# A change to a kernel

A Trainium2 kernel in raw Bass. Each change is traced through the code before it is run; then its result is given, and at the end why.

## The inputs

From the reference program:

~~~python
D_MODEL = 1024
BATCH = 1
SEQ = 1024
DEPTH = 2
DEC_BATCH = 8
DEC_SEQ = 1
PAST_LEN = 2048
PAGE_SIZE = 128
N_MIXERS = 2
HEAD_DIM = 64
RWKV_HEADS = D_MODEL // HEAD_DIM
DECAY_LORA = 64
AAA_LORA = 64
GATE_LORA = 128
N_MIX_VEC = 6
ATT_HEADS = D_MODEL // HEAD_DIM
KV_HEADS = 4
GROUP = ATT_HEADS // KV_HEADS
WINDOW = 128
ATT_BLOCK = 128
ROPE_DIM = HEAD_DIM // 4
ROPE_THETA = 500000.0
D_FF = 4 * D_MODEL
N_RWKV = (DEPTH + N_MIXERS - 1) // N_MIXERS
N_ATTN = DEPTH // N_MIXERS
NORM_EPS = 1e-6
LNX_EPS = 64e-5
N_ADA = 6
kernel_name = 'rwkv7_swa_sink_hybrid_decode_step'
~~~

The reference program's inputs, by name, type and shape:

~~~text
x_prompt: float32 [1, 1024, 1024]
x_sample: float32 [8, 1, 1024]
c_prompt: float32 [1, 1024]
c_sample: float32 [8, 1024]
state_wkv: float32 [1, 8, 16, 64, 64]
state_shift: float32 [1, 8, 1024]
cache_k: float32 [1, 8, 128, 4, 64]
cache_v: float32 [1, 8, 128, 4, 64]
norm1_g: float32 [2, 1024]
norm2_g: float32 [2, 1024]
ada_w: float32 [2, 1024, 6144]
ada_b: float32 [2, 6144]
mlp_up: float32 [2, 1024, 4096]
mlp_down: float32 [2, 4096, 1024]
final_g: float32 [1024]
rw_mix: float32 [1, 6, 1024]
rw_wr: float32 [1, 1024, 1024]
rw_wk: float32 [1, 1024, 1024]
rw_wv: float32 [1, 1024, 1024]
rw_wo: float32 [1, 1024, 1024]
rw_w0: float32 [1, 1024]
rw_w1: float32 [1, 1024, 64]
rw_w2: float32 [1, 64, 1024]
rw_a0: float32 [1, 1024]
rw_a1: float32 [1, 1024, 64]
rw_a2: float32 [1, 64, 1024]
rw_g1: float32 [1, 1024, 128]
rw_g2: float32 [1, 128, 1024]
rw_kk: float32 [1, 1024]
rw_ka: float32 [1, 1024]
rw_rk: float32 [1, 16, 64]
rw_lnx_g: float32 [1, 1024]
rw_lnx_b: float32 [1, 1024]
at_wqkv: float32 [1, 1024, 1536]
at_bqkv: float32 [1, 1536]
at_wo: float32 [1, 1024, 1024]
at_sink: float32 [1, 16]
~~~

## The kernel

This version passes the check below. Parts that the changes do not touch are left out, as marked.

~~~python
from contextlib import ExitStack, contextmanager
import numpy as np
import concourse.bass as bass
from concourse import mybir
F32 = mybir.dt.float32
F32R = mybir.dt.float32r
ALU = mybir.AluOpType
ACT = mybir.ActivationFunctionType
AX = mybir.AxisListType.X
D = 1024
DB = D // 128
SEQ = 1024
DEC = 8
# ... lines 14 to 17 left out
HD = 64
HEADS = D // HD
C = 64
NCH = SEQ // C
# ... lines 22 to 101 left out
def build(nc, io):
    with ExitStack() as root:
        net = Net()
        net.nc, net.io = nc, io
        def sb(name, shape, dt=F32):
            return root.enter_context(nc.sbuf_tensor(name, shape, dt))
# ... lines 108 to 119 left out
        net.sM = scratch("scr_M", [NCH, DB, 128, C])
        net.sT = scratch("scr_T", [NCH, DB, 128, C])
# ... lines 122 to 125 left out
        with ExitStack() as rwkv:
            net.sprev = rwkv.enter_context(nc.sbuf_tensor("sprev", [128, DB, DEC], F32))
            net.pend = rwkv.enter_context(nc.sbuf_tensor("pend", [128, DB, NCH], F32))
# ... lines 129 to 157 left out
        with ExitStack() as ops:
            operands(net, ops, "at", False)
            with ExitStack() as heads:
                def hb(name, shape):
                    return heads.enter_context(nc.sbuf_tensor(name, shape, F32))
                net.Q = hb("Q", [128, DB, TOK])
# ... lines 164 to 250 left out
        def sb(name, shape, dt=F32):
            return ctx.enter_context(nc.sbuf_tensor(name, shape, dt))
# ... lines 253 to 266 left out
        s_dv = sem("s_dv")
# ... lines 268 to 358 left out
class Norm:
    def __init__(self, net, ctx, tag, gain, shift, keep=None, split=True, sq=None, rs=None, ps=None):
# ... lines 361 to 367 left out
        self.s_mean, self.s_root, self.s_rs = sem("mean"), sem("root"), sem("rs")
        self.s_xn, self.s_h, self.s_hi, self.s_lo = sem("xn"), sem("h"), sem("hi"), sem("lo")
        self.s_smp, self.s_dv = sem("smp"), sem("dv")
# ... lines 371 to 377 left out
    def act(self, act):
        net = self.net
        for b in range(DB):
            if b >= 2:
                act.wait_ge(self.s_used, b - 1)
            act.activation(self.sq[:, b % 2, :], net.X[:, b, :], ACT.Square).then_inc(self.s_sq, 1)
# ... lines 384 to 396 left out
    def dve(self, dve):
# ... lines 398 to 401 left out
        dve.reciprocal(self.rs[:], self.rs[:]).then_inc(self.s_rs, 1)
# ... lines 403 to 465 left out
    def multiply_by_block(self, pe, p, s, cols, lo, used, before=None):
# ... lines 467 to 496 left out
def stage_mlp(net, layer):
# ... lines 498 to 501 left out
    with ExitStack() as ctx:
        def sb(name, shape, dt=F32):
            return ctx.enter_context(nc.sbuf_tensor(f"mlp{layer}_{name}", shape, dt))
# ... lines 505 to 509 left out
        smp = sb("smp", [128, DEC])
        pan = Panels(net, ctx, f"mlp{layer}p")
        s_relu, s_sqr, s_gh, s_gl, s_smp = sem("relu"), sem("sqr"), sem("gh"), sem("gl"), sem("smp")
# ... lines 513 to 555 left out
        def _(dve):
# ... lines 557 to 561 left out
            with dve.Fori(0, FF_GROUPS) as g:
# ... lines 563 to 570 left out
                with dve.Fori(0, DB // 2) as j:
                    for s in range(2):
                        add_gated(dve, net, pan, g * GP + DB + j * 2 + s, j * 2 + s, gate, smp[:], s_added, s_smp, g * DB + j * 2 + s)
# ... lines 574 to 693 left out
        def sb(name, shape, dt=F32):
            return ctx.enter_context(nc.sbuf_tensor(f"lora_{name}", shape, dt))
# ... lines 696 to 703 left out
        s_w2, s_in, s_ps, s_out, s_dv, s_ready = sem("w2"), sem("inner"), sem("ps"), sem("out"), sem("dv"), sem("ready")
# ... lines 705 to 794 left out
        def sb(name, shape, dt=F32):
            return ctx.enter_context(nc.sbuf_tensor(f"r_{name}", shape, dt))
# ... lines 797 to 852 left out
def stage_k(net):
    nc, io = net.nc, net.io
    with ExitStack() as ctx:
        def sb(name, shape, dt=F32):
            return ctx.enter_context(nc.sbuf_tensor(f"k_{name}", shape, dt))
# ... lines 858 to 864 left out
        M = sb("M", [128, NCH, C])
        pM = ctx.enter_context(nc.psum_tensor("k_pM", [128, NCH, C], F32))
# ... lines 867 to 870 left out
        s_m, s_out, s_bq, s_dv = sem("max"), sem("out"), sem("bonus"), sem("dv")
# ... lines 872 to 895 left out
        def _(pe):
# ... lines 897 to 905 left out
            def systems(b, s):
                for c in range(NCH):
# ... lines 908 to 911 left out
            def squares(b):
                pe.wait_ge(s_bsev, b + 1)
                for n in range(NT):
                    pe.wait_ge(s_sq, b * NT + n + 1)
                    ins = pe.matmul(ps[:, n, 0:TT], headsum, sq[:, n * TT:(n + 1) * TT], start=True, stop=True)
                ins.then_inc(s_ss, 1)
            def body(b, s, i):
# ... lines 919 to 922 left out
                squares(b)
# ... lines 924 to 932 left out
        def _(act):
# ... lines 934 to 943 left out
            def body(b, s, i):
# ... lines 945 to 947 left out
                for n in range(NT):
                    t = slice(n * TT, (n + 1) * TT)
                    act.activation(sq[:, t], pan.acc[:, n, 0:TT], ACT.Square, scale=col("rw_kk", b)).then_inc(s_sq, 1)
# ... lines 951 to 979 left out
        def _(dve):
# ... lines 981 to 997 left out
            lt = net.const[:, at:at + C].unsqueeze(1).to_broadcast([128, NCH, C])
# ... lines 999 to 1036 left out
def stage_v(net):
    nc, io = net.nc, net.io
    with ExitStack() as ctx:
        def sb(name, shape, dt=F32):
            return ctx.enter_context(nc.sbuf_tensor(f"v_{name}", shape, dt))
# ... lines 1042 to 1058 left out
        half = NCH // 2
# ... lines 1060 to 1210 left out
class Samples:
    ROWS = HD // NCH
# ... lines 1213 to 1216 left out
        def sb(name, shape):
            return ctx.enter_context(nc.sbuf_tensor(f"step_{name}", shape, F32))
        sem = lambda name: net.semaphore(f"step_{name}")
        self.cols = sb("cols", [128, 4, DB, DEC])
        self.rows = sb("rows", [DEC, 5, D])
        self.vec = sb("vec", [128, 6, HD])
        self.S = sb("S", [128, HD, HD])
        self.t1, self.t2, self.t3 = (sb(n, [128, self.ROWS, HD]) for n in ("t1", "t2", "t3"))
        self.sa, self.y = sb("sa", [128, self.ROWS]), sb("y", [128, HD])
        self.s_in, self.s_S, self.s_t, self.s_tev = sem("in"), sem("S"), sem("t"), sem("tev")
        self.s_rows, self.s_vec, self.s_dv, self.s_out = sem("rows"), sem("vec"), sem("dv"), sem("out")
    def load(self, sp):
        net = self.net
        for i, src in enumerate((net.sAt, net.sRt, net.sBt, net.sKt)):
            sp.dma_start(self.cols[:, i], src[:, :, SEQ:TOK].rearrange("b p t -> p b t")).then_inc(self.s_in, 16)
        sp.dma_start(self.S[:], net.io["state_wkv"][0].rearrange("s h i j -> (s h) i j")).then_inc(self.s_S, 16)
        sp.dma_start(self.vec[:, 5, :], net.sV[SEQ:TOK].rearrange("s (h d) -> (s h) d", d=HD)).then_inc(self.s_vec, 16)
    def turn(self, pe, banks):
        pe.wait_ge(self.s_in, 64)
        for n in range(10):
            i, h = n // 2, n % 2
            if n >= 2:
                pe.wait_ge(self.s_tev, n - 1)
            for q in range(4):
                src = self.cols[:, i, 4 * h + q, :] if i < 4 else self.net.Ps[:, 4 * h + q, :]
                ins = pe.transpose(banks[n % 2][0:DEC, q, :], src, c_(self.net, "ident"))
            ins.then_inc(self.s_t, 1)
        pe.wait_ge(self.s_tev, 10)
    def spread(self, act, banks):
        for n in range(10):
            act.wait_ge(self.s_t, n + 1)
            act.activation(self.rows[:, n // 2, (n % 2) * 512:(n % 2) * 512 + 512].rearrange("s (q c) -> s q c", q=4), banks[n % 2][0:DEC], ACT.Copy).then_inc(self.s_tev, 1)
        act.wait_ge(self.s_tev, 10)
        act.dma_start(self.net.sSmp.rearrange("i s c -> s i c"), self.rows[:]).then_inc(self.s_rows, 16)
        act.wait_ge(self.s_rows, 16)
        for i in range(5):
            act.dma_start(self.vec[:, i, :], self.net.sSmp[i].rearrange("s (h d) -> (s h) d", d=HD)).then_inc(self.s_vec, 16)
    def step(self, dve, c, part):
        At, Rt, Bt, Kt, P, V = (self.vec[:, i, :] for i in range(6))
        shape = [128, self.ROWS, HD]
        along_j = lambda x: x.unsqueeze(1).to_broadcast(shape)
        along_i = lambda x: x.unsqueeze(2).to_broadcast(shape)
        rows = bass.ds(c * self.ROWS, self.ROWS)
        S, t1, t2, t3, sa, y = self.S[:, rows, :], self.t1[:], self.t2[:], self.t3[:], self.sa[:], self.y[:, rows]
        work = [
            lambda: dve.tensor_tensor(t1, S, along_j(At), ALU.mult),
            lambda: dve.tensor_tensor(t3, along_i(V[:, rows]), along_j(Kt), ALU.mult),
            lambda: dve.tensor_reduce(sa, t1, AX, ALU.add),
            lambda: dve.tensor_tensor(S, S, t3, ALU.add),
            lambda: dve.tensor_tensor(t2, along_i(sa), along_j(Bt), ALU.mult),
            lambda: dve.tensor_tensor(S, S, t2, ALU.add),
            lambda: dve.tensor_tensor(t1, S, along_j(Rt), ALU.mult),
            lambda: dve.tensor_reduce(y, t1, AX, ALU.add),
            lambda: dve.tensor_tensor(S, S, along_j(P), ALU.mult),
        ]
        assert len(work) == self.LINKS
        reads_last = (0, 2, 3, 4, 5, 6, 7, 8)
        for n in range(3 * part, 3 * part + 3):
            if n in reads_last:
                dve.wait_ge(self.s_dv, c * self.LINKS + n + 1)
            work[n]().then_inc(self.s_dv, 1)
    def store(self, sp):
        sp.wait_ge(self.s_dv, NCH * self.LINKS + 1)
        sp.dma_start(self.net.io["out_wkv_sample"][0].rearrange("s h i j -> (s h) i j"), self.S[:]).then_inc(self.s_out, 16)
        sp.dma_start(self.net.sY.rearrange("s (h d) -> (s h) d", d=HD), self.y[:]).then_inc(self.s_out, 16)
        sp.wait_ge(self.s_out, 32)
def stage_scan(net):
    nc, io = net.nc, net.io
    Q = DB // 2
    BODY = 4
    with ExitStack() as ctx:
        def sb(name, shape, dt=F32):
            return ctx.enter_context(nc.sbuf_tensor(f"c_{name}", shape, dt))
        def sem(name):
            return net.semaphore(f"c_{name}")
        ARI = sb("ARI", [128, 2, DB, 3, 2, C])
        BK = sb("BK", [128, 2, 2, 2, DB, 128])
        Z = sb("Z", [128, 2, 2, DB, C])
        V = sb("V", [128, 2, 2, DB, 128])
        G = sb("G", [128, 2, DB, 5, C])
        S, U, SA = sb("S", [128, DB, 128]), sb("U", [128, DB, 128]), sb("SA", [128, DB, 128])
        Sd = sb("Sd", [128, DB, 128])
# ... lines 1299 to 1305 stand in the diff
        pK = ctx.enter_context(nc.psum_tensor("c_pK", [128, 2, 512], F32))
        smp = Samples(net, ctx)
        s_zero, s_zero2, s_ld = sem("zero"), sem("zero2"), [sem("ld0"), sem("ld1")]
        s_U, s_SA, s_D, s_Y, s_G, s_Gev = sem("U"), sem("SA"), sem("D"), sem("Y"), sem("G"), sem("Gev")
        s_Ua, s_Ud, s_Sa, s_Sd, s_S = sem("Ua"), sem("Ud"), sem("Sa"), sem("Sd"), sem("S")
        s_dec, s_dS, s_eye = sem("dec"), sem("dS"), sem("eye")
        s_ym, s_yc, s_ysq, s_yv, s_yr, s_yi, s_yn = sem("ym"), sem("yc"), sem("ysq"), sem("yv"), sem("yr"), sem("yi"), sem("yn")
        s_yT, s_yTe, s_ydv, s_yz = sem("yT"), sem("yTe"), sem("ydv"), sem("yz")
        s_Yev, s_yst = sem("Yev"), [sem("yst0"), sem("yst1")]
        s_T, s_Tev, s_out = sem("T"), sem("Tev"), sem("out")
        ident = c_(net, "ident")
        lt_at, le_at = CONST_AT["lt"], CONST_AT["le"]
        maskK = net.const[:, lt_at:lt_at + 192].unsqueeze(1).unsqueeze(1).to_broadcast([128, 2, 2, 192])
        maskB = net.const[:, le_at:le_at + 128].unsqueeze(1).to_broadcast([128, 4, 128])
        LOADS = 15
        Y0 = 3
        block = ctx.enter_context(nc.Block())
        def chunks(eng, work):
            with eng.Fori(0, NCH // BODY - 1) as i:
                for k in range(BODY):
                    work(i * BODY + k, k, i, False)
            for k in range(BODY):
                work(NCH - BODY + k, k, NCH // BODY - 1, k == BODY - 1)
        heads = lambda y: y.rearrange("p q (a d) -> p (q a) d", a=2)
        each = lambda x: x.unsqueeze(2).to_broadcast([128, Q * 2, HD])
        @block.sync
        def _(sp):
            smp.load(sp)
            sp.wait_ge(s_zero, 4)
            sp.wait_ge(s_zero2, 2)
            with sp.Fori(0, NCH // BODY) as i:
                for s in range(2):
                    two = i * 2 + s
                    sp.wait_ge(s_Y, two * 2 + 1)
                    t = bass.ds(two * 2 * C, 2 * C)
                    for n, src in enumerate((net.sAt, net.sRt)):
                        sp.dma_start(ARI[:, s, :, n].rearrange("p b c t -> p b (c t)"), src[:, :, t].rearrange("b p t -> p b t")).then_inc(s_ld[s], 16)
                    for n, src in enumerate((net.sBt, net.sKt)):
                        for h in range(2):
                            r = slice(64 * h, 64 * h + 64)
                            for c in range(2):
                                sp.dma_start(BK[r, s, c, n, :, r], src[:, r, bass.ds(two * 2 * C + c * C, C)].rearrange("b p t -> p b t")).then_inc(s_ld[s], 16)
                    for c in range(2):
                        rows = net.sV[bass.ds(two * 2 * C + c * C, C)].rearrange("t (b h d) -> h t b d", h=2, d=HD)
                        for h in range(2):
                            r = slice(64 * h, 64 * h + 64)
                            sp.dma_start(V[r, s, c, :, r], rows[h]).then_inc(s_ld[s], 16)
                    sp.dma_start(Z[:, s].rearrange("p c b t -> p (c b) t"), net.sT[bass.ds(two * 2, 2)].rearrange("c b p t -> p (c b) t")).then_inc(s_ld[s], 16)
            smp.store(sp)
        @block.gpsimd
        def _(pool):
            pool.memset(BK[:, 1], 0.0).then_inc(s_zero2, 1)
            pool.memset(V[:], 0.0).then_inc(s_zero2, 1)
            pool.wait_ge(s_eye, 2)
            def work(c, k, i, last):
                s, cc = k // 2, k % 2
                decay = net.pend[:, :, bass.ds(c, 1)]
                pool.wait_ge(s_S, c + 1)
                pool.wait_ge(s_D, c + 1)
                if not last:
                    diagonal(c + 1, (k + 1) % BODY)
# ... lines 1367 to 1378 stand in the diff
                                   net.pend[:, :, bass.ds(c, 1)].to_broadcast([128, DB, C]), ALU.mult).then_inc(s_dec, 1)
            diagonal(0, 0)
            chunks(pool, work)
            for k in range(Y_LAG):
                normalise(NCH + k, k)
        @block.tensor
        def _(pe):
            def mm(out, b, lhsT, rhs, start, stop):
                h = b % 2
                return pe.matmul(out[64 * h:64 * h + 64, b // 2, :], lhsT, rhs, start=start, stop=stop, skip_group_check=True, tile_position=(0, 64 * h))
            def grams(c, k, i, half):
                s, cc = k // 2, k % 2
                if half == 0 and cc == 0:
                    pe.wait_ge(s_ld[s], i * 16 * LOADS + 16 * LOADS)
                pe.wait_ge(s_dec, c + 1)
                pe.wait_ge(s_Gev, c * 4 + half * 2 + 2)
                for q in range(4):
                    b = 4 * half + q
                    pe.matmul(pB[:, q, :], BK[:, s, cc, 0, b, :], ARI[:, s, b, 1:3, cc, :], start=True, stop=True, skip_group_check=True)
                    ins = pe.matmul(pK[:, q // 2, (q % 2) * 192:(q % 2) * 192 + 192], BK[:, s, cc, 1, b, :], ARI[:, s, b, :, cc, :], start=True, stop=True, skip_group_check=True)
                ins.then_inc(s_G, 1)
            def chunk(c, k, i, last):
                s, cc, g = k // 2, k % 2, k % 2
                pe.wait_ge(s_S, c + 1)
                pe.wait_ge(s_Ua, c + 1)
                pe.wait_ge(s_Ud, c + 1)
                for b in range(DB):
                    mm(pU, b, ARI[:, s, b, 0, cc, :], S[:, b, :], b < 2, False)
                pe.wait_ge(s_Gev, c * 4 + 6)
                for b in range(DB):
                    ins = mm(pU, b, G[:, g, b, 2, :], V[:, s, cc, b, :], False, True)
                ins.then_inc(s_U, 1)
                ahead = (c + 1, (k + 1) % BODY, i + (k + 1) // BODY)
                if not last:
                    grams(*ahead, 0)
                pe.wait_ge(s_Ua, c + 2)
                pe.wait_ge(s_Ud, c + 2)
                for b in range(DB):
                    ins = mm(pSA, b, Z[:, s, cc, b, :], U[:, b, :], b < 2, True)
                ins.then_inc(s_SA, 1)
                pe.wait_ge(s_Yev, c + 1)
                for b in range(DB):
                    mm(pD, b, G[:, g, b, 4, :], V[:, s, cc, b, :], b < 2, False)
                for b in range(DB):
                    mm(pY, b, ARI[:, s, b, 1, cc, :], S[:, b, :], b < 2, False)
                pe.wait_ge(s_Sa, c + 2)
                pe.wait_ge(s_Sd, c + 2)
                for b in range(DB):
                    ins = mm(pD, b, G[:, g, b, 1, :], SA[:, b, :], False, True)
                ins.then_inc(s_D, 1)
                for b in range(DB):
                    mm(pY, b, G[:, g, b, 3, :], V[:, s, cc, b, :], False, False)
                    ins = mm(pY, b, G[:, g, b, 0, :], SA[:, b, :], False, True)
                ins.then_inc(s_Y, 1)
                if not last:
# ... lines 1434 to 1440 stand in the diff
                ins.then_inc(s_yT, 1)
            smp.turn(pe, (pT, pY))
            for half in range(2):
                grams(0, 0, 0, half)
            pe.wait_ge(s_yz, 1)
            chunks(pe, chunk)
            for k in range(Y_LAG):
                turn(NCH + k, k)
            pe.wait_ge(s_yTe, NCH + Y_LAG + 1)
            pe.wait_ge(s_S, NCH + 1)
            for n in range(2):
                pe.wait_ge(s_Tev, n + 1)
                for q in range(4):
                    ins = pe.transpose(pT[:, q, :], S[:, 4 * n + q, :], ident)
                ins.then_inc(s_T, 1)
        def halves(h, out, src):
            for a in range(2):
                r = slice(64 * a, 64 * a + 64)
                yield out[r, h::2, r], src[64 * h:64 * h + 64, :, r]
        @block.scalar
        def _(act):
            smp.spread(act, (pT, pY))
            def work(c, k, i, last):
                act.wait_ge(s_U, c + 1)
                for o, p in halves(0, U, pU):
                    ins = act.activation(o, p, ACT.Copy)
                ins.then_inc(s_Ua, 1)
                act.wait_ge(s_SA, c + 1)
# ... lines 1469 to 1475 stand in the diff
            def turned(c, k, i):
                e = (k - Y_LAG) % BODY
                slot, place = e // 2, e % 2
                act.wait_ge(s_yT, c + 1)
                if k == 1:
                    act.wait_ge(s_yst[1], i * 16 + 16)
                elif k == 3:
                    act.wait_ge(s_yst[0], i * 16 + 16)
                act.activation(Yt[:, slot, :, place, :].rearrange("p (q h) t -> p q h t", h=2), pT[:].rearrange("p q (h t) -> p q h t", h=2), ACT.Copy).then_inc(s_yTe, 1)
# ... lines 1485 to 1500 stand in the diff
            act.wait_ge(s_Tev, 3)
            for h in range(2):
                r = slice(64 * h, 64 * h + 64)
                act.dma_start(io["out_wkv_prompt"][0, 0].rearrange("(b h) i j -> h i b j", h=2)[h], St[r, :, r]).then_inc(s_out, 16)
            act.wait_ge(s_yst[0], (NCH // BODY + 1) * 16)
            act.wait_ge(s_yst[1], (NCH // BODY + 1) * 16 + 16)
            act.wait_ge(s_out, 32)
        @block.vector
        def _(dve):
            for buf in (BK[:, 0], U[:], SA[:], S[:]):
                dve.memset(buf, 0.0).then_inc(s_zero, 1)
            for h in range(2):
                r = slice(64 * h, 64 * h + 64)
# ... lines 1514 to 1527 stand in the diff
                b = slice(4 * half, 4 * half + 4)
                dve.tensor_tensor(G[:, g, b, 0:2].rearrange("p b i t -> p b (i t)"), pB[:], maskB, ALU.mult).then_inc(s_Gev, 1)
                dve.tensor_tensor(G[:, g, b, 2:5].rearrange("p (q b) i t -> p q b (i t)", q=2), pK[:, :, 0:384].rearrange("p q (b x) -> p q b x", b=2), maskK, ALU.mult).then_inc(s_Gev, 1)
            def work(c, k, i, last):
                g = k % 2
                dve.wait_ge(s_U, c + 1)
# ... lines 1534 to 1544 stand in the diff
                ins.then_inc(s_Sd, 1)
                smp.step(dve, c, 1)
                variance(c)
                dve.wait_ge(s_D, c + 2)
                dve.wait_ge(s_dS, c + 1)
                for h in range(2):
# ... lines 1551 to 1584 stand in the diff
        self.pan = Panels(net, ctx, tag)
        self.smp = ctx.enter_context(net.nc.sbuf_tensor(f"{tag}_smp", [128, DEC], F32))
        self.s_smp = net.semaphore(f"{tag}_smp")
    def sp(self, sp):
        with sp.Fori(0, DB // 2) as j:
            for s in range(2):
                self.load(sp, j, s)
    def load(self, sp, j, s):
        self.pan.load(sp, j * 2 + s, s, panel_of(self.w, j * 256 + s * 128))
    def pool(self, pool):
        with pool.Fori(0, DB // 2) as j:
            for s in range(2):
                self.pan.split(pool, j * 2 + s, s, j)
    def pe(self, pe, ready=None):
        with pe.Fori(0, DB // 2) as j:
            for s in range(2):
                self.pan.multiply(pe, j * 2 + s, s, self.net.HH, self.net.HL, ready=ready)
    def dve_start(self, dve):
        dve.sem_inc(self.pan.low, self.pan.LOW0)
        dve.sem_inc(self.pan.done, self.pan.DONE0)
        dve.sem_inc(self.pan.free, NT)
    def dve(self, dve):
        with dve.Fori(0, DB // 2) as j:
            for s in range(2):
                m = j * 2 + s
                add_gated(dve, self.net, self.pan, m, m, self.gate, self.smp[:], self.pan.free, self.s_smp, m)
def stage_rwkv_out(net):
    nc, io = net.nc, net.io
    with ExitStack() as ctx:
        def sb(name, shape, dt=F32):
            return ctx.enter_context(nc.sbuf_tensor(f"o_{name}", shape, dt))
        def sem(name):
            return net.semaphore(f"o_{name}")
        proj = Project(net, ctx, "op", io["rw_wo"][0], mod_part(net, 0, 2))
        rows, sq = sb("rows", [DEC, D]), sb("sq", [DEC, D])
        mean, var = sb("mean", [DEC, HEADS]), sb("var", [DEC, HEADS])
        smp = sb("smp", [128, DB, DEC])
        y, bv, g = (sb(n, [128, 2, TOK]) for n in ("y", "bv", "g"))
        tb = ctx.enter_context(nc.psum_tensor("o_tb", [128, 2, 4, 128], F32))
        s_x, s_y, s_root, s_n, s_t, s_tev = sem("x"), sem("y"), sem("root"), sem("n"), sem("t"), sem("tev")
        s_var, s_dv = sem("var"), sem("dv")
        s_bg, s_in, s_aff, s_u, s_hi, s_lo = [sem("bg0"), sem("bg1")], sem("in"), sem("aff"), sem("u"), sem("hi"), sem("lo")
        ident = c_(net, "ident")
        block = ctx.enter_context(nc.Block())
        @block.sync
        def _(sp):
            def load(b):
                s = b % 2
                if b >= 2:
                    sp.wait_ge(s_lo, b - 1)
                sp.dma_start(y[:, s, 0:SEQ], net.sYc[b][:, Y_PAD * C:Y_PAD * C + SEQ]).then_inc(s_bg[s], 16)
                sp.dma_start(bv[:, s, :], net.sBV[b]).then_inc(s_bg[s], 16)
                sp.dma_start(g[:, s, :], net.sG[b]).then_inc(s_bg[s], 16)
            sp.dma_start(rows[:], net.sY).then_inc(s_y, 16)
            load(0)
            for s in range(2):
                proj.load(sp, 0, s)
            for b in range(1, DB):
                load(b)
            sp.dma_start(net.X[:], net.x_saved).then_inc(s_x, 16)
            with sp.Fori(1, DB // 2) as j:
                for s in range(2):
                    proj.load(sp, j, s)
        @block.gpsimd
        def _(pool):
            proj.pool(pool)
        @block.tensor
        def _(pe):
            pe.wait_ge(s_n, 1)
            for b in range(DB):
                ins = pe.transpose(tb[:, b // 4, b % 4, 0:DEC], rows[:, b * 128:(b + 1) * 128], ident[0:DEC, 0:DEC])
            ins.then_inc(s_t, 1)
            proj.pe(pe, ready=(s_lo, 1))
        @block.scalar
        def _(act):
            act.wait_ge(s_var, 1)
            act.activation(var[:], var[:], ACT.Sqrt).then_inc(s_root, 1)
            act.wait_ge(s_t, 1)
            act.activation(smp[:].rearrange("p (h q) v -> p h q v", h=2), tb[:, :, :, 0:DEC], ACT.Copy).then_inc(s_tev, 1)
            def affine(b):
# ... lines 1665 to 1675 left out
        def _(dve):
# ... lines 1677 to 1680 left out
            each = lambda v: v.unsqueeze(2).to_broadcast([DEC, HEADS, HD])
            dve.wait_ge(s_y, 16)
            ch.link(dve.tensor_reduce(mean[:], x, AX, ALU.add))
            ch.link(dve.tensor_scalar(mean[:], mean[:], 1.0 / HD, None, ALU.mult))
            ch.link(dve.tensor_tensor(x, x, each(mean[:]), ALU.subtract))
# ... lines 1686 to 1689 left out
            ch.link(dve.reciprocal(var[:], var[:]))
            dve.tensor_tensor(x, x, each(var[:]), ALU.mult).then_inc(s_n, 1)
            dve.wait_ge(s_tev, 1)
            def samples(b):
                dve.wait_ge(s_bg[b % 2], 48 * (b // 2 + 1))
                dve.tensor_copy(y[:, b % 2, SEQ:TOK], smp[:, b, :]).then_inc(s_in, 1)
# ... lines 1696 to 1712 left out
def stage_qkv(net):
    nc, io = net.nc, net.io
    with ExitStack() as ctx:
        def sb(name, shape, dt=F32):
            return ctx.enter_context(nc.sbuf_tensor(f"q_{name}", shape, dt))
# ... lines 1718 to 1727 left out
        s_ang, s_x, s_t, s_tev, s_sw, s_rot, s_dv, s_kd = sem("ang"), sem("x"), sem("t"), sem("tev"), sem("sw"), sem("rot"), sem("dv"), sem("kd")
# ... lines 1729 to 1753 left out
        def _(pe):
# ... lines 1755 to 1776 left out
            def body(b, s, i):
# ... lines 1778 to 1780 left out
                else:
                    partners(b + 3, blk(net.Q, b - 1))
            around(pe, body)
            partners(DB + 3, net.Q[:, DB - 1, :])
        @block.scalar
        def _(act):
# ... lines 1787 to 1806 left out
            with act.Fori(0, DB) as b:
                add_bias(b + 4, blk(net.Q, b), b + at)
        @block.vector
        def _(dve):
# ... lines 1811 to 1839 left out
            with dve.Fori(0, DB) as b:
                rotate(b + 4, blk(net.Q, b))
            dve.wait_ge(s_dv, 11 * 3 * NT)
            dve.wait_ge(s_kd, 8)
def stage_attend_samples(net):
    nc, io = net.nc, net.io
    with ExitStack() as ctx:
        def sb(name, shape, dt=F32):
            return ctx.enter_context(nc.sbuf_tensor(f"as_{name}", shape, dt))
# ... lines 1849 to 1862 left out
        s_t, s_tev, s_q, s_ST, s_STev, s_R, s_dv = sem("t"), sem("tev"), sem("q"), sem("ST"), sem("STev"), sem("R"), sem("dv")
# ... lines 1864 to 1944 left out
        def _(dve):
# ... lines 1946 to 1949 left out
            for a in range(2):
                r = slice(64 * a, 64 * a + 64)
                q = net.Q[r, :, SEQ:TOK].rearrange("p b s -> p s b")
# ... lines 1953 to 1965 left out
            ch.link(dve.reciprocal(den[:], den[:]))
# ... lines 1967 to 1981 left out
def stage_attend(net):
    nc, io = net.nc, net.io
    TILES = SEQ // 128
    with ExitStack() as ctx:
        def sb(name, shape, dt=F32):
            return ctx.enter_context(nc.sbuf_tensor(f"at_{name}", shape, dt))
# ... lines 1988 to 1990 left out
        S = sb("S", [128, 2, 4, 256])
# ... lines 1992 to 1999 left out
        s_t, s_tev, s_o, s_hi, s_lo, s_dv, s_dv2 = sem("t"), sem("tev"), sem("o"), sem("hi"), sem("lo"), sem("dv"), sem("dv2")
# ... lines 2001 to 2023 left out
        def _(pool):
            def queries(t, k):
                if not (isinstance(t, int) and t == 0 and k < 2):
                    pool.wait_ge(s_s, t * KV + k - 1)
                for a in range(2):
                    r = slice(64 * a, 64 * a + 64)
                    pool.tensor_copy(Qs[r, k % 2, a::2], net.Q[r, 2 * k:2 * k + 2, bass.ds(t * 128, 128)]).then_inc(s_qs, 1)
# ... lines 2031 to 2110 left out
        def _(dve):
# ... lines 2112 to 2132 left out
            def normal(t, k):
# ... lines 2134 to 2139 left out
                dve.reciprocal(den[:, s], den[:, s]).then_inc(s_dv2, 1)
# ... lines 2141 to 2171 left out
def stage_final(net):
    nc, io = net.nc, net.io
    with ExitStack() as ctx:
# ... lines 2175 to 2179 left out
        s_zero, s_t, s_tev, s_out = net.semaphore("f_zero"), net.semaphore("f_t"), net.semaphore("f_tev"), [net.semaphore("f_out0"), net.semaphore("f_out1")]
# ... lines 2181 to 2250 left out
~~~

## The check

Each version is built for the chip and then run in the instruction-level simulator with its race detector on. The run must end, and the outputs must be finite and agree with the reference within bounds. A version can fail by a data race, a semaphore race, a deadlock, NaN or inf, wrong values, a read of memory that it has not written, or a refusal by the build. The simulator fills memory that was never written with NaN and refuses most reads of bytes that still belong to an earlier tile.

## Change 1, to the kernel above

~~~diff
--- before.py
+++ after.py
@@ -1299,7 +1299,7 @@
         eye = sb("eye", [128, C])
         Y = sb("Y", [128, BODY, Q, 128])
         ysq = sb("ysq", [128, Q * 2, HD])
-        ym, yv = sb("ym", [128, Q * 2]), sb("yv", [128, Q * 2])
+        ym, yv, yi = (sb(n, [128, Q * 2]) for n in ("ym", "yv", "yi"))
         Yt = sb("Yt", [128, 2, DB, 2, C])
         St = sb("St", [128, DB, 128])
         pU, pSA, pD, pY, pB, pT = (ctx.enter_context(nc.psum_tensor(f"c_p{n}", [128, Q, 128], F32)) for n in ("U", "A", "D", "Y", "B", "T"))
@@ -1367,12 +1367,15 @@
                 pool.tensor_tensor(Sd[:], S[:], decay.to_broadcast([128, DB, 128]), ALU.mult).then_inc(s_dS, 1)
                 normalise(c, k)
             def normalise(c, k):
+                y = heads(Y[:, (k - 3) % BODY])
+                pool.wait_ge(s_yi, c + 1)
+                pool.tensor_tensor(y, y, each(yi[:]), ALU.mult).then_inc(s_yn, 1)
                 y = heads(Y[:, (k - 1) % BODY])
                 pool.wait_ge(s_ym, c + 1)
                 pool.tensor_tensor(y, y, each(ym[:]), ALU.subtract).then_inc(s_yc, 1)
-                y = heads(Y[:, (k - 2) % BODY])
-                pool.wait_ge(s_yi, c + 1)
-                pool.tensor_tensor(y, y, each(yv[:]), ALU.mult).then_inc(s_yn, 1)
+                pool.wait_ge(s_yc, c + 2)
+                pool.wait_ge(s_yv, c + 1)
+                pool.tensor_tensor(ysq[:], y, y, ALU.mult).then_inc(s_ysq, 1)
             def diagonal(c, k):
                 pool.wait_ge(s_Y, c + 1)
                 pool.tensor_tensor(ARI[:, k // 2, :, 2, k % 2, :], eye[:].unsqueeze(1).to_broadcast([128, DB, C]),
@@ -1434,7 +1437,7 @@
                     grams(*ahead, 1)
                 turn(c, k)
             def turn(c, k):
-                pe.wait_ge(s_yn, c + 1)
+                pe.wait_ge(s_yn, c + 2)
                 pe.wait_ge(s_yTe, c + 1)
                 for q in range(Q):
                     ins = pe.transpose(pT[:, q, :], Y[:, (k - Y_LAG) % BODY, q, :], ident)
@@ -1469,7 +1472,7 @@
                 for o, p in halves(0, SA, pSA):
                     ins = act.activation(o, p, ACT.Copy)
                 ins.then_inc(s_Sa, 1)
-                squares(c, k)
+                root(c)
                 act.wait_ge(s_Y, c + 1 + Y0)
                 act.activation(Y[:, k], pY[:], ACT.Copy).then_inc(s_Yev, 1)
                 turned(c, k, i)
@@ -1485,16 +1488,14 @@
                 if place == 1:
                     act.wait_ge(s_yTe, c + 2)
                     act.dma_start(net.sYc[:, :, bass.ds(c * C, 2 * C)].rearrange("b p t -> p b t"), Yt[:, slot].rearrange("p b c t -> p b (c t)")).then_inc(s_yst[slot], 16)
-            def squares(c, k):
-                act.wait_ge(s_yc, c + 2)
+            def root(c):
                 act.wait_ge(s_yv, c + 1)
-                act.activation(ysq[:], heads(Y[:, (k - 1) % BODY]), ACT.Square).then_inc(s_ysq, 1)
                 act.activation(yv[:], yv[:], ACT.Sqrt).then_inc(s_yr, 1)
             act.wait_ge(s_yz, 1)
             chunks(act, work)
             for k in range(Y_LAG):
+                root(NCH + k)
                 turned(NCH + k, k, NCH // BODY)
-                squares(NCH + k, k)
             for n in range(2):
                 act.wait_ge(s_T, n + 1)
                 act.activation(St[:, 4 * n:4 * n + 4, :], pT[:], ACT.Copy).then_inc(s_Tev, 1)
@@ -1514,14 +1515,15 @@
                 dve.tensor_copy(eye[r], ident[r, r]).then_inc(s_eye, 1)
             for n, buf in enumerate((Y, ysq, Yt)):
                 dve.memset(buf[:], 0.0).then_inc(s_ydv, 1)
-            dve.wait_ge(s_ydv, 3)
+            dve.memset(yv[:], 1.0).then_inc(s_ydv, 1)
+            dve.wait_ge(s_ydv, 4)
             dve.sem_inc(s_yz, 1)
             dve.wait_ge(s_zero, 4)
             dve.sem_inc(s_S, 1)
             dve.sem_inc(s_Y, Y0)
             dve.sem_inc(s_Gev, 2)
             dve.sem_inc(s_yst[1], 16)
-            for x in (s_yc, s_ysq, s_yn, s_yTe, smp.s_dv, s_Yev, s_Ua, s_Ud, s_Sa, s_Sd, s_Tev, s_D):
+            for x in (s_yc, s_ysq, s_yn, s_yr, s_yTe, smp.s_dv, s_Yev, s_Ua, s_Ud, s_Sa, s_Sd, s_Tev, s_D):
                 dve.sem_inc(x, 1)
             def masked(c, g, half):
                 dve.wait_ge(s_G, c * 2 + half + 1)
@@ -1534,11 +1536,11 @@
                 for o, p in halves(1, U, pU):
                     ins = dve.tensor_copy(o, p)
                 ins.then_inc(s_Ud, 1)
+                inverse(c)
+                smp.step(dve, c, 0)
                 if not last:
                     dve.wait_ge(s_Y, c + Y0)
                     masked(c + 1, 1 - g, 0)
-                smp.step(dve, c, 0)
-                mean(c, k, c)
                 dve.wait_ge(s_SA, c + 1)
                 for o, p in halves(1, SA, pSA):
                     ins = dve.tensor_copy(o, p)
@@ -1551,34 +1553,35 @@
                     for (o, p), (d, _) in zip(halves(h, S, pD), halves(h, Sd, pD)):
                         ins = dve.tensor_tensor(o, p, d, ALU.add)
                 ins.then_inc(s_S, 1)
+                smp.step(dve, c, 2)
+                mean(c, k, c)
                 if not last:
                     masked(c + 1, 1 - g, 1)
-                smp.step(dve, c, 2)
-                inverse(c)
             def mean(c, k, made):
                 dve.wait_ge(s_Yev, made + 1)
                 dve.wait_ge(s_yc, c + 1)
                 dve.tensor_reduce(ym[:], heads(Y[:, (k - 1) % BODY]), AX, ALU.add).then_inc(s_ydv, 1)
-                dve.wait_ge(s_ydv, 3 + c * 2 + 1)
+                dve.wait_ge(s_ydv, 4 + c * 2 + 2)
                 dve.tensor_scalar(ym[:], ym[:], 1.0 / HD, None, ALU.mult).then_inc(s_ym, 1)
             def variance(c):
                 dve.wait_ge(s_ysq, c + 1)
-                dve.wait_ge(s_yn, c + 1)
                 dve.tensor_reduce(yv[:], ysq[:], AX, ALU.add).then_inc(s_ydv, 1)
-                dve.wait_ge(s_ydv, 3 + c * 2 + 2)
+                dve.wait_ge(s_ydv, 4 + c * 2 + 1)
                 dve.tensor_scalar(yv[:], yv[:], 1.0 / HD, LNX_EPS, ALU.mult, ALU.add).then_inc(s_yv, 1)
             def inverse(c):
                 dve.wait_ge(s_yr, c + 1)
-                dve.reciprocal(yv[:], yv[:]).then_inc(s_yi, 1)
+                dve.wait_ge(s_yn, c + 1)
+                dve.reciprocal(yi[:], yv[:]).then_inc(s_yi, 1)
             for half in range(2):
                 masked(0, 0, half)
             dve.wait_ge(smp.s_S, 16)
             dve.wait_ge(smp.s_vec, 96)
             chunks(dve, work)
             for k in range(Y_LAG):
+                inverse(NCH + k)
+                dve.wait_ge(s_yi, NCH + k + 1)
+                variance(NCH + k)
                 mean(NCH + k, k, NCH)
-                variance(NCH + k)
-                inverse(NCH + k)
 class Project:
     def __init__(self, net, ctx, tag, w, gate):
         self.net, self.w, self.gate = net, w, gate
~~~

### Trace

1. Hunks in order.
- Allocation: new `yi` [128, 8] fp32, 32 bytes per partition.
- Pool `normalise`: multiply moves first, slot k-3, scaled by `yi`; subtract stays on slot k-1; a squaring into `ysq` is added.
- PE `turn`: `s_yn` threshold c+1 becomes c+2.
- ACT `work`: `squares` becomes `root(c)`, only the Sqrt on `yv`; in the tail `root` precedes `turned`.
- DVE setup: `yv` memset to 1.0, `s_ydv` wait 4, `s_yr` primed with 1.
- DVE `work`: `inverse(c)` and `step(c,0)` go before `masked(c+1,..,0)`; `mean` goes after `step(c,2)`.
- DVE helpers: `s_ydv` constants; `inverse` waits `s_yn` and writes `yi`; the tail runs inverse, a wait on `s_yi`, variance, mean.

2. The lag. `Y_LAG` is defined in unseen lines, but `turned` fixes it: it waits `s_yst[1]` at k == 1, so (1 - Y_LAG) % 4 must be 2, giving 3. Thus `turn(c)` transposes slot (k-3)%4, chunk c-3. Should the multiply be on k-3? `normalise(c)` now does that, and `s_yn` is 1 + (c+1) = c+2 afterwards. The new threshold is exactly that value.

3. Does chunk 0 meet its own statistics? ACT writes slot 0 at c=0. `mean(1)` reads (1-1)=0, pool subtracts and squares slot 0 in `normalise(1)`, bringing `s_ysq` to 3. `variance(2)` waits `s_ysq` 3, `root(2)` waits `s_yv` 3 and brings `s_yr` to 4. `inverse(3)` waits 4, and `normalise(3)` multiplies slot (3-3)=0 after `s_yi` 4. The pairing is right. For chunk 7: mean at 8, variance and root at 9, inverse and multiply at 10, slot (2-3)%4 = 3 = 7%4. For chunk 15: `mean(16)` on slot 3, `variance(17)`, `root(17)`, `inverse(18)`, multiply on slot (2-3)%4 = 3. All three agree.

4. First trips on unwritten bytes? `inverse(0)` reads `yv`, now memset to 1.0 and covered by `dve.wait_ge(s_ydv, 4)`. `yi` is written there before pool reads it behind `s_yi` 1. `variance(0)` reads `ysq`, memset to zero, so `yv` becomes LNX_EPS and its root's inverse is about 39.5, finite, and multiplies zeros in slot 2. Slots 1, 2, 3 are zeros on c=0,1,2. Nothing reads NaN.

5. `s_ydv` counts. Four memsets, then per trip variance's reduce and mean's reduce, in that order. Variance waits 4+2c+1 and mean 4+2c+2; at c=0 these are 5 and 6. The tail also runs variance before mean. At c=18 they are 41 and 42, consistent with 4 + 2*19 = 42.

6. `yv` overwritten too early? `variance(c)` writes it while `inverse(c)` may still read it. Both are on DVE. Between them `step(c,1)` begins with n=3 and waits `s_dv` >= 9c+4, met only when op 2 of `step(c,0)`, issued after `inverse(c)`, has completed. The VectorE queue is strict FIFO per the Trainium skill's PSUM page, and the kernel itself covers two copies by one increment on the last (`s_Sd`). In the tail no step intervenes, and the added `dve.wait_ge(s_yi, NCH + k + 1)` does the work. ACT's in-place Sqrt of the preceding trip finished before `inverse(c)` got past `s_yr` c+1.

7. `yi` overwritten while pool multiplies? `inverse(c)` waits `s_yn` c+1, which is the prime plus c multiplies, the last being in `normalise(c-1)`.

8. `ysq`: pool overwrites it in `normalise(c)` only after `s_yv` c+1, which `variance(c)` posts after its reduce. The square reads the subtract's output: `pool.wait_ge(s_yc, c + 2)` counts prime plus c+1 subtracts, so it covers that subtract. The GPSIMD page warns that consecutive Pool instructions do not synchronise cores; here the same partitions are touched and the wait exists anyway. The multiply in `normalise(c+1)` works on slot k-2, whose subtract and square were in `normalise(c-1)`, both behind the `s_yc` wait of `normalise(c)`.

9. Ring reuse. ACT writes `Y[:, k]` at c after `s_Y` c+4, chunk c's own increment. Chunk c stands behind `turn(c-1)` on PE, which read slot (k-4)%4 = k; MATMULs complete in order by the tensor engine page. So at c=5 slot 1 is rewritten only after `turn(4)` read chunk 1, and the multiply preceded that through `s_yn`.

10. The tail subtracts from old slots. `normalise(17)` subtracts on slot 0, holding chunk 12, which `turn(15)` transposes. Is that ordered? Before its subtract pool passes `s_yi` 18, from `inverse(17)`, which waits `s_yr` 18, from `root(16)`. ACT issues `root(16)` after `turned(15)` waited `s_yT` 16. So `turn(15)` is done. `normalise(18)` writes slot 1: `inverse(18)` needs `root(17)`, issued after `turned(16)`, hence after `turn(16)`. Both are closed.

11. Cycles? In trip c, `inverse(c)` needs `root(c-1)` (from `variance(c-1)`) and the multiply of `normalise(c-1)` (from `inverse(c-1)`). `variance(c)` needs the square of `normalise(c-1)`, which needs `mean(c-1)` and `variance(c-1)`. All are earlier on DVE. Pool's `Sd` for c stands behind that square, also earlier. ACT's `root(c)` needs `variance(c)`, which comes after `Sd` copies but before the wait on `s_D`; ACT's `s_Sa` increment precedes `root(c)`, so PE can proceed. `mean(c)` needs `s_Yev` c+1, ACT trip c-1. `turn(c)` needs `inverse(c)`, near the start of trip c. `masked(c+1, ..,1)` now follows `mean(c)`, which needs nothing from `grams(c+1,1)`. In the tail, `inverse(17)` needs `root(16)`, which ACT now issues before `turned(16)`; `variance(16)` feeds it. The last PE wait on `s_yTe`, for 20, is 1 + 19.

12. Primes. `s_yr` gets 1 from DVE and increments from ACT, but `root(0)` needs `variance(0)`, after the prime and after `inverse(0)`. `s_ysq` is now posted by pool behind `s_yv` 1, also after the prime. No wait can be met by a wrong increment.

13. Remaining places. `masked(c+1,0)` keeps its `s_Y` c+3 wait, so the G slot reuse is unchanged. `step` parts keep the order 0, 1, 2. The new pool square is all SBUF, so GpSimd's lack of PSUM access does not matter. Growth is 32 bytes against a freed nothing; the unseen residents prevent a total.

14. Weighing: no fault was found. The riskiest access is the tail's subtract on slots 0 and 1 still owed to the transposes, closed by `root(NCH + k)` standing after the previous `turned` on ACT together with `dve.wait_ge(s_yr, c + 1)`. The next is `yv` in `variance`, closed by step 6. The forecast is a pass, with a small residue for unseen lines and space.

Verdict before the run: it passes the check (chance of passing: 90 in 100).

### Result

The version passed the check.

## Why change 1 passed

A near version deadlocked:

~~~text
DeadlockException: Deadlock detected!
simulate(): machine quiescent with 8 timeline(s) still parked — deadlock:
  Core 0: DVE waits for an instruction of its own.
  The program has branches, so an instruction said to be still to come may never run.
  Core 0: DVE is stuck at I-6968 (TensorScalarPtr, kernel.py:1570): c_ydv (Sem135) is 5 and must be >= 6. DVE I-6962 (TensorReduce, kernel.py:1568) adds 1 on each pass of its loop, and DVE is stuck in that loop at I-6968; 21 more instructions would add to it.
[cut]
~~~

From that version to this one:

~~~diff
--- before.py
+++ after.py
@@ -1562,10 +1562,10 @@
                 dve.wait_ge(s_yc, c + 1)
                 dve.tensor_reduce(ym[:], heads(Y[:, (k - 1) % BODY]), AX, ALU.add).then_inc(s_ydv, 1)
-                dve.wait_ge(s_ydv, 4 + c * 2 + 1)
+                dve.wait_ge(s_ydv, 4 + c * 2 + 2)
                 dve.tensor_scalar(ym[:], ym[:], 1.0 / HD, None, ALU.mult).then_inc(s_ym, 1)
             def variance(c):
                 dve.wait_ge(s_ysq, c + 1)
                 dve.tensor_reduce(yv[:], ysq[:], AX, ALU.add).then_inc(s_ydv, 1)
-                dve.wait_ge(s_ydv, 4 + c * 2 + 2)
+                dve.wait_ge(s_ydv, 4 + c * 2 + 1)
                 dve.tensor_scalar(yv[:], yv[:], 1.0 / HD, LNX_EPS, ALU.mult, ALU.add).then_inc(s_yv, 1)
             def inverse(c):
@@ -1579,8 +1579,8 @@
             chunks(dve, work)
             for k in range(Y_LAG):
-                mean(NCH + k, k, NCH)
                 inverse(NCH + k)
                 dve.wait_ge(s_yi, NCH + k + 1)
                 variance(NCH + k)
+                mean(NCH + k, k, NCH)
 class Project:
     def __init__(self, net, ctx, tag, w, gate):
~~~

The change moves `mean(c, k, c)` behind `variance(c)` in each DVE trip, while both helpers still count their reduces on the one semaphore `s_ydv`. Each waits for its own reduce by position, so the constants must follow the issue order. After four memsets, trip 0 takes `s_ydv` to 5 with variance's reduce and to 6 with mean's. `dve.wait_ge(s_ydv, 4 + c * 2 + 1)` in `variance` and `4 + c * 2 + 2` in `mean` ask for exactly 5 and 6.

The near version had these two the other way round. Its `variance(0)` added the fifth count and waited for 6, which only the later `mean(0)` on the same queue could supply. The message says this: the `TensorScalarPtr` is stuck because `c_ydv` is 5 and must be >= 6, and "DVE waits for an instruction of its own".

The tail must use the same order. With the new constants and the near version's tail, `mean(16)` would raise 36 to 37 and wait for 38 (not run). The passing version puts `mean(NCH + k, k, NCH)` last there. The deciding rule, that an in-order queue cannot be released by its own later instruction, comes from the code and the message.

On a chip. No chip run of this version is shown, and a pass in the simulator leaves that open.

The trace in hindsight. The forecast was right. Step 5 decided it: 5 and 6 at c=0, 41 and 42 at c=18 recount correctly, and it checked the tail order too.

Step 8 says "both behind the `s_yc` wait of `normalise(c)`". The increment which that wait needs is on the subtract of `normalise(c)`, which pool issues after the square of `normalise(c-1)`. The square of `normalise(c-1)` posts `s_ysq`, and it is also covered by `variance(c)` waiting `s_ysq` c+1, then `root(c)`, then `inverse(c+1)` and `s_yi` c+2. The conclusion stands.

Step 2 infers `Y_LAG` from `turned`; the slot test fixes it only modulo 4, and its definition is left out. The run settles the simulator's view of steps 6 and 10, and the space total left open in step 13.

To carry over. When two helpers that share one counting semaphore change issue order on an in-order queue, recount each helper's wait constant against the new order, in the loop and in the tail. A constant one too high waits for an instruction queued behind it.
